# A change to a kernel

A Trainium2 kernel in raw Bass. Each change is traced through the code before it is run; then its result is given, and at the end why.

## The inputs

From the reference program:

~~~python
D_MODEL = 1024
BATCH = 1
SEQ = 128
DEPTH = 2
DEC_BATCH = 1
DEC_SEQ = 1024
PAST_LEN = 128
GRID_W = 64
EPS = 1e-6
CHUNK = 64
Q_BLOCK = 128
MLA_HEADS = 4
Q_LORA = 256
KV_LORA = 128
NOPE_DIM = 64
ROPE_DIM = 32
MLA_V_DIM = 64
ROPE_BASE = 10000.0
MLA_SCALE = (NOPE_DIM + ROPE_DIM) ** -0.5
GLA_HEADS = 4
GLA_DK = 64
GLA_DV = 64
GLA_GATE_RANK = 16
GLA_TAU = 16.0
GDN_HEADS = 8
GDN_DK = 64
GDN_DV = 64
CONV_W = 3
N_EXPERTS = 16
EXPERT_FF = 1024
EC_CAPACITY = 2
MLA_W = MLA_HEADS * MLA_V_DIM
GLA_QK = GLA_HEADS * GLA_DK
GLA_W = GLA_HEADS * GLA_DV
GDN_QK = GDN_HEADS * GDN_DK
GDN_W = GDN_HEADS * GDN_DV
MIX_W = MLA_W + GLA_W + GDN_W
IN_SIZES = (Q_LORA, KV_LORA, ROPE_DIM,
            GLA_QK, GLA_QK, GLA_W, 2 * GLA_GATE_RANK, GLA_W,
            GDN_QK, GDN_QK, GDN_W, GDN_W, 2 * GDN_HEADS, 2 * GDN_HEADS)
IN_DIM = sum(IN_SIZES)
kernel_name = 'hybrid_mla_gla_gdn_ec_flow_step'
~~~

The reference program's inputs, by name, type and shape:

~~~text
x_prompt: float32 [1, 128, 1024]
x_sample: float32 [1, 1024, 1024]
cache_ckv: float32 [1, 2, 128, 128]
cache_krope: float32 [1, 2, 128, 32]
state_gla: float32 [1, 2, 2, 4, 64, 64]
state_gdn: float32 [1, 2, 2, 8, 64, 64]
c: float32 [1, 1024]
c_ctx: float32 [1024]
w_in: float32 [2, 1024, 3552]
mla_q_norm: float32 [2, 256]
mla_wq_b: float32 [2, 256, 384]
mla_kv_norm: float32 [2, 128]
mla_wkv_b: float32 [2, 128, 512]
gla_wg: float32 [2, 2, 16, 256]
gla_bg: float32 [2, 2, 256]
gla_out_norm: float32 [2, 64]
gdn_conv: float32 [2, 3, 1536]
gdn_a_log: float32 [2, 2, 8]
gdn_dt_bias: float32 [2, 2, 8]
gdn_out_norm: float32 [2, 64]
w_out: float32 [2, 1024, 1024]
w_mod: float32 [2, 1024, 6144]
b_mod: float32 [2, 6144]
sandwich_norms: float32 [2, 4, 1024]
w_router: float32 [2, 1024, 16]
w_e1: float32 [2, 16, 1024, 1024]
w_e3: float32 [2, 16, 1024, 1024]
w_e2: float32 [2, 16, 1024, 1024]
~~~

## The kernel

This version passes the check below. Parts that the changes do not touch are left out, as marked.

~~~python
from contextlib import ExitStack, contextmanager
import numpy as np
import concourse.bass as bass
from concourse import mybir
F32 = mybir.dt.float32
I32 = mybir.dt.int32
U32 = mybir.dt.uint32
ALU = mybir.AluOpType
ACT = mybir.ActivationFunctionType
AX = mybir.AxisListType
P = 128
D = 1024
# ... lines 13 to 18 left out
TILES = ROWS // P
# ... lines 20 to 26 left out
H_GLA, GK = 4, 64
RANK = 16
TAU = 16.0
H_GDN = 8
GQ = H_GLA * GK
DQ = H_GDN * GK
IN_DIM = 3552
C_QLAT, C_KVLAT, C_KROPE = 0, 256, 384
C_GQ, C_GK, C_GV, C_GLR, C_GZ = 416, 672, 928, 1184, 1216
C_DQ, C_DK, C_DV, C_DZ, C_DB, C_DA = 1472, 1984, 2496, 3008, 3520, 3536
# ... lines 37 to 41 left out
CAP = CAP_S + CAP_P
# ... lines 43 to 59 left out
    def sb(self, name, shape, dt=F32):
        return self.ctx.enter_context(self.nc.sbuf_tensor(f"{self.name}_{name}_{self.layer}", shape, dt))
    def ps(self, name, shape, dt=F32):
        return self.ctx.enter_context(self.nc.psum_tensor(f"{self.name}_{name}_{self.layer}", shape, dt))
    def sem(self, name):
        s = self.ctx.enter_context(self.nc.semaphore(f"{self.name}_{name}_{self.layer}"))
        self.sems.append(s)
        if not name.endswith("_steps"):
            self.shared(len(self.sems)).sem_inc(s, 1)
        return s
# ... lines 70 to 77 left out
        st = Stage(nc, name, ctx, layer)
# ... lines 79 to 107 left out
COLS = [[(C_KVLAT, 160), (C_GLR, 32), (C_DB, 32)], [(C_DQ, 512)], [(C_DK, 512)], [(C_DV, 512)], [(C_GQ, 512)],
        [(C_GV, 256), (C_GZ, 256)], [(C_DZ, 512)], [(C_QLAT, 256)]]
WIDE = 4 * 512
# ... lines 111 to 121 left out
def front(nc, T, B, l):
# ... lines 123 to 128 left out
    GB, GL = 2 * H_GDN, 2 * GQ
# ... lines 130 to 145 left out
    with stage(nc, "front", l) as st:
# ... lines 147 to 150 left out
        c0 = st.sb("c0", [P, TILES, 224])
# ... lines 152 to 157 left out
        logit, absl, la = st.sb("logit", [P, GL]), st.sb("absl", [P, GL]), st.sb("la", [P, 2, GL])
# ... lines 159 to 164 left out
        gates, alog, dt = st.sb("gates", [P, TILES, 2 * GB]), st.sb("alog", [P, GB]), st.sb("dt", [P, GB])
# ... lines 166 to 178 left out
        turned = tr[:, 0:4, :].rearrange("p (s b) (k c) -> p s (b k) c", s=2, c=P)
# ... lines 180 to 202 left out
        gate_in, squared, yrs_l, scaled_v, added_l = (st.sem(x) for x in ("gate_in", "squared", "yrs_l", "scaled_v", "added_l"))
# ... lines 204 to 208 left out
        with st.block() as block:
            @block.sync
            def _(sp):
# ... lines 212 to 228 left out
                def store_mod(n):
                    sp.wait_ge(row_done, 4 * (n - own_rows) + 5)
                    for q in range(4):
                        c = n * WIDE + q * 512
                        dst = T["mod"][:, c:c + 512] if n < 3 else T["mod_next"][:, q * 512:(q + 1) * 512]
                        sp.dma_start(dst, row[quad2(q), :]).then_inc(mod_out, 16)
                def load_tables(i):
                    rows = T["mod"] if i or not residual else T["mod_next"]
# ... lines 237 to 241 left out
                def load_wide(i):
# ... lines 243 to 245 left out
                    if n < 3:
                        src = wmod[:, k, n * WIDE:(n + 1) * WIDE]
                    else:
                        src = T["w_mod"][l + 1].rearrange("(k p) n -> p k n", p=P)[:, k, 0:WIDE]
# ... lines 250 to 274 left out
                def store_conv(i):
# ... lines 276 to 280 left out
                    dst = T["qkv"][3 * g * P:(3 * g + 3) * P, p * 512:(p + 1) * 512].rearrange("(t p) c -> p t c", p=P)
# ... lines 282 to 532 left out
            def _(act):
                own, step = asem, Steps()
                win = T["w_in"][l].rearrange("(k p) n -> p k n", p=P)
                def evict(n, t):
# ... lines 537 to 541 left out
                    else:
# ... lines 543 to 546 left out
                        gates = {C_GZ: 256, C_DZ: 0}.get(COLS[n][-1][0], size)
# ... lines 548 to 647 left out
            def _(dve):
# ... lines 649 to 737 left out
                def key_step(j):
# ... lines 739 to 767 left out
                    if 2 <= j <= TILES + 1:
# ... lines 769 to 772 left out
                        dve.scalar_tensor_tensor(la[:, t % 2], logit[:], 0.0, absl[:], ALU.min, ALU.subtract).then_inc(own, step())
                        dve.wait_ge(own, step.n)
                        dve.tensor_scalar(la[:, t % 2], la[:, t % 2], 1.0 / TAU, None, ALU.mult).then_inc(la_v, 1)
# ... lines 776 to 795 left out
                def head_norms(i):
# ... lines 797 to 804 left out
                    dve.tensor_tensor(y, y, hss[:].unsqueeze(2).to_broadcast([P, 3 * H_GDN, GK]), ALU.mult).then_inc(y_done, 1)
# ... lines 806 to 813 left out
CH = 64
GROUPS = 5
KEYS_W = 10 * P
def scan(nc, T, B, l):
    H, G, PR = H_GDN, H_GLA, H_GDN // 2
    chunks = [2, 4, 4, 4, 4]
    first = [0, 2, 6, 10, 14]
# ... lines 821 to 838 left out
    with stage(nc, "scan", l) as st:
        beta, la = st.sb("beta", [P, 2, 32]), st.sb("la", [P, 2, 32])
        qk = st.sb("qk", [P, 4, 2 * DQ])
# ... lines 842 to 845 left out
        PM = st.sb("PM", [P, 32, CH])
        A = st.sb("A", [P, 2, 32, CH])
        TT = st.sb("TT", [P, 32, CH])
        nwT = st.sb("nwT", [P, 2, 2, 8, CH])
# ... lines 850 to 856 stand in the diff
        sdec = st.sb("sdec", [P, 2, PR, GK])
        od = st.sb("od", [P, 2, H, GK])
        gin = st.sb("gin", [P, 2, 3 * GQ])
        E, Ei = st.sb("E", [P, 2, GQ]), st.sb("Ei", [P, 2, GQ])
        el = st.sb("el", [P, 2, 2, 2])
        gT = st.sb("gT", [P, 2, 4, P])
        gA = st.sb("gA", [P, 2, 4, CH])
        SG = st.sb("SG", [P, 2, 2, 2, GK])
        og = st.sb("og", [P, 2, 2, G, GK])
# ... lines 866 to 889 left out
        qk_in, gl_in, s_in = (st.sem(x) for x in ("qk_in", "gl_in", "s_in"))
        gate_in, v_in = ([st.sem(f"{x}{i}") for i in range(2)] for x in ("gate_in", "v_in"))
        small_p, kT_p, qT_p, D_p, G_p, X_p, Z_p, w_p, u_p = (st.sem(x) for x in (
            "small_p", "kT_p", "qT_p", "D_p", "G_p", "X_p", "Z_p", "w_p", "u_p"))
        ws_p, kv_p, av_p, gg_p, gT_p, gA_p, gV_p, gQ_p = (st.sem(x) for x in (
# ... lines 895 to 901 stand in the diff
        od_out = [st.sem("od_out0"), st.sem("od_out1")]
        og_out = [st.sem("og_out0"), st.sem("og_out1")]
# ... lines 904 to 906 left out
        half = lambda i: slice(i * CH, (i + 1) * CH)
        quad = lambda i: slice(i * 32, (i + 1) * 32)
        before, after = [quad(0), quad(3)], [quad(1), quad(2)]
        late_cols = [slice(32, 64), slice(0, 32)]
# ... lines 911 to 916 stand in the diff
                def rows(name, d, at, n, c0, c1):
# ... lines 918 to 963 stand in the diff
# ... lines 964 to 966 left out
                for t0, n in ((0, 1), (1, TILES - 1)):
                    r = proj_row(t0)
                    sp.dma_start(latents[:, t0:t0 + n], T["proj"][r:r + n * P, 0:QL].rearrange("(t p) c -> p t c", p=P)).then_inc(lat_in, 16)
# ... lines 970 to 1008 left out
# ... lines 1009 to 1022 stand in the diff
                    x = la[:, g % 2, 0:n]
                    pe.matmul(pA[:, 3, 0:n], cumB, x, start=True, stop=True)
                    pe.matmul(pA[:, 3, 32:32 + n], strB, x, start=True, stop=True)
                    for a in range(2):
                        mm = pe.matmul(pA[half(a), 3, 64:64 + n], B.ones[:, 0:CH], RD[:, a].rearrange("p m d r -> p (m d r)")[:, 0:n], start=True, stop=True)
                    mm.then_inc(small_p, 1)
# ... lines 1029 to 1035 stand in the diff
                        pe.wait_ge(eg_a, g + 2)
                    for j in range(8):
                        mm = pe.transpose(pA[:, 2 * i + j // 4, (j % 4) * P:(j % 4 + 1) * P], qk[:, 2 * i + j // 4, DQ + (j % 4) * P:DQ + (j % 4 + 1) * P], ident)
                    mm.then_inc(kT_p, 1)
                def turn_queries(g, i):
                    pe.wait_ge(kT_a, halves[g][i] + 2)
# ... lines 1042 to 1050 left out
                def grams(g, m):
# ... lines 1052 to 1055 left out
                    else:
                        pe.wait_ge(P_v, 2 * (first[g] + m - 2) + 3)
# ... lines 1058 to 1062 left out
                                               kq[half(a), 0:2 + s:1 + s, 4 * m + r, half(d)], start=True, stop=True)
# ... lines 1064 to 1070 stand in the diff
                            b = 16 * i + j
                            mm = pe.matmul(pA[after[d], i, 32 * j:32 * j + 32], PM[before[d], b, late_cols[d]], NB[before[d], b, :], start=True, stop=True)
                    mm.then_inc(X_p, 1)
# ... lines 1074 to 1080 stand in the diff
                            mm = pe.matmul(pA[before[d], 2 + i, 32 * j:32 * j + 32], NB[after[d], b, :], TT[after[d], b, late_cols[d]], start=True, stop=True)
                    mm.then_inc(Z_p, 1)
                def weights(g, i):
                    h = halves[g][i]
# ... lines 1085 to 1091 stand in the diff
                    for j in range(8):
                        for d in range(2):
                            for a in range(2):
                                b = 16 * i + 2 * j + a
                                mm = pe.matmul(pA[half(a), d, j * CH:(j + 1) * CH], Rk[half(d), b, :], TT[half(d), b, :], start=True, stop=True)
                    mm.then_inc(w_p, 1)
                def values(g, i):
# ... lines 1099 to 1105 stand in the diff
                        for d in range(2):
                            mm = pe.matmul(pA[half(d), 2 + j // 8, (j % 8) * CH:(j % 8 + 1) * CH], TT[half(d), 16 * i + j, :], v[half(d), g % 2, 2 * i + j // 8, j % 8, :], start=True, stop=True)
                    mm.then_inc(u_p, 1)
                def read_state(g, m):
                    c, s, n = first[g] + m, g % 2, min(g, 1)
                    if m == 0:
                        pe.wait_ge(w_a, halves[g][-1] + 2)
                        pe.wait_ge(u_a, halves[g][-1] + 2)
                        pe.wait_ge(kend_l, first[g] + chunks[g] + 1)
# ... lines 1115 to 1143 left out
                def first_latents(j):
                    def bank(name, t):
                        i = turn[name, t]
                        if i >= 2:
                            pe.wait_ge(taken, i)
                        return ring[:, i % 2, :]
                    if 0 <= j - 1 < TILES:
                        t = j - 1
                        pe.wait_ge(taken, turn["latent", t] + 2)
                        pe.wait_ge(wq_v, 3)
                        b = bank("project", t)
                        for k in range(2):
                            mm = pe.matmul(b[:, 0:H_MLA * QD], qlT[:, k, :], wq[:, k, :], start=k == 0, stop=k == 1)
                        mm.then_inc(made, 1)
                    if j < TILES:
                        pe.wait_ge(lat_in, 33)
                        b = bank("latent", j)
                        for k in range(2):
                            mm = pe.transpose(b[:, k * P:(k + 1) * P], latents[:, j, k * P:(k + 1) * P], ident)
                        mm.then_inc(made, 1)
                    if 0 <= j - 2 < TILES:
                        t = j - 2
                        pe.wait_ge(qa_v, t + 2)
                        b = bank("queries", t)
                        for h in range(H_MLA):
                            mm = pe.transpose(b[:, h * P:(h + 1) * P], qa[:, t % 2, h, :], ident)
                        mm.then_inc(made, 1)
# ... lines 1171 to 1206 left out
                def attend(i):
                    if i % 2 or i == 0:
                        scores((i + 1) // 2)
# ... lines 1210 to 1216 stand in the diff
                        pe.wait_ge(sg_v, 2 * h + 1)
                    pe.matmul(pA[:, 0, :], cumB, E[:].rearrange("p m c -> p (m c)"), start=True, stop=True)
# ... lines 1219 to 1250 left out
                def gla_state(g, h, m):
                    n = min(h, 1)
                    if m == 0:
                        pe.wait_ge(gV_a, h + 2)
                        if h == 1:
                            pe.wait_ge(s_in, 129)
                    pe.wait_ge(sg_v, 2 * h + m + 1)
                    for r in range(2):
                        for d in range(2):
                            for a in range(2):
                                mm = pe.matmul(pA[half(d), 2 + a, (2 * m + r) * CH:(2 * m + r + 1) * CH], gT[half(a), 0, 2 * m + r, half(d)], SG[half(a), n, d, r, :], start=True, stop=True)
                    mm.then_inc(gQ_p, 1)
                for k in range(-1, GROUPS):
                    g = k + 1
                    at = starts[g]
                    if g == GROUPS:
# ... lines 1267 to 1271 left out
                        attend(at + 8)
# ... lines 1273 to 1280 stand in the diff
                        turn_queries(g, 0)
                        first_latents(2)
# ... lines 1283 to 1301 left out
                        gla_state(g, h, 1)
# ... lines 1303 to 1310 stand in the diff
                        write_state(k, 0)
# ... lines 1312 to 1385 left out
            def _(act):
                def small(g):
                    n = chunks[g] * H
                    act.wait_ge(small_p, g + 2)
                    act.activation(eg[:, g % 2, :, 0:n], pA[:, 3, 0:96].rearrange("p (a b) -> p a b", b=32)[:, :, 0:n], ACT.Exp).then_inc(eg_a, 1)
                def two_banks(i):
                    return pA[:, 2 * i:2 * i + 2, :].rearrange("p b c -> p (b c)")
                def turned(g, i, which, made, done):
                    act.wait_ge(made, halves[g][i] + 2)
                    act.activation(kq[:, which, 8 * i:8 * i + 8, :].rearrange("p j c -> p (j c)"), two_banks(i), ACT.Copy).then_inc(done, 1)
# ... lines 1396 to 1398 left out
                def gla_gates(h):
                    act.wait_ge(gg_p, h + 2)
                    act.activation(E[:].rearrange("p m c -> p (m c)"), pA[:, 0, :], ACT.Exp).then_inc(ge_a, 1)
# ... lines 1402 to 1405 left out
                    act.activation(gT[:].rearrange("p a j c -> p (a j c)"), two_banks(1), ACT.Copy).then_inc(gT_a, 1)
# ... lines 1407 to 1413 stand in the diff
                    for d in range(2):
                        q = after[d]
                        act.activation(NB[q, 16 * i:16 * i + 16, :].rearrange("p b c -> p (b c)"), pA[q, i, :], ACT.Copy).then_inc(X_a, 1)
                def merged_z(g, i):
                    act.wait_ge(Z_p, halves[g][i] + 2)
                    for d in range(2):
                        q = before[d]
                        act.activation(TT[q, 16 * i:16 * i + 16, late_cols[d]], pA[q, 2 + i, :].rearrange("p (b c) -> p b c", c=32), ACT.Copy, scale=-1.0).then_inc(Z_a, 1)
# ... lines 1422 to 1432 left out
                def first_latents(j):
                    if 0 <= j - 1 < TILES:
                        t = j - 1
                        if t:
                            act.wait_ge(qa_v, t + 1)
                        i = turn["project", t]
                        act.wait_ge(made, i + 2)
                        act.activation(q.rearrange("p h e -> p (h e)"), ring[:, i % 2, 0:H_MLA * QD], ACT.Copy).then_inc(taken, 1)
                    if j < TILES:
                        i = turn["latent", j]
                        act.wait_ge(made, i + 2)
                        act.activation(qlT.rearrange("p k c -> p (k c)"), ring[:, i % 2, 0:QL], ACT.Copy).then_inc(taken, 1)
                    if 0 <= j - 2 < TILES:
                        t = j - 2
                        i = turn["queries", t]
                        act.wait_ge(made, i + 2)
                        if t >= 2:
                            act.wait_ge(q_out[t % 2], 16 * (t // 2) + 1)
                        act.activation(qst[:, t % 2], ring[:, i % 2, :], ACT.Copy).then_inc(taken, 1)
                        act.wait_ge(taken, i + 2)
                        act.dma_start(T["qT"][:, :, t * P:(t + 1) * P].rearrange("h p c -> p h c"), qst[:, t % 2].rearrange("p (h c) -> p h c", h=H_MLA)).then_inc(q_out[t % 2], 16)
# ... lines 1454 to 1505 left out
                for g in range(GROUPS):
# ... lines 1507 to 1514 stand in the diff
                        turned(g, 0, 1, qT_p, qT_a)
                        first_latents(2)
# ... lines 1517 to 1526 left out
                        gla_values(h)
# ... lines 1528 to 1535 stand in the diff
                            decays(g, i)
# ... lines 1537 to 1585 left out
            @block.gpsimd
# ... lines 1587 to 1600 stand in the diff
                    pool.tensor_tensor(kend[:, g % 2, 8 * m:8 * m + 8], k, wide(eg[:, g % 2, 1, 8 * m:8 * m + 8], GK), ALU.mult).then_inc(kend_l, 1)
                    pool.tensor_tensor(Rk[:, 8 * m:8 * m + 8], k, wide(eg[:, g % 2, 0, 8 * m:8 * m + 8], GK), ALU.mult).then_inc(Rk_l, 1)
                own, step = lsem, Steps()
                def substitute(lo, hi):
                    for i in range(lo, hi):
# ... lines 1606 to 1608 left out
                        pool.tensor_tensor(x, wide(Tb[:, 0:i, i], n), NB[:, i + 1:32, i].unsqueeze(1).to_broadcast([P, i, n]), ALU.mult).then_inc(own, step())
                        pool.wait_ge(own, step.n)
                        pool.tensor_tensor(Tb[:, 0:i, i + 1:32], Tb[:, 0:i, i + 1:32], x, ALU.add).then_inc(own, step())
                def mask(g, i):
                    pool.wait_ge(E_a, halves[g][i] + 2)
                    x = dec[:, 2 * i:2 * i + 2, :].rearrange("p m (h i) -> p m h i", i=CH)
                    for m in range(2):
                        pool.tensor_tensor(x[:, m], x[:, m], m64.unsqueeze(1).to_broadcast([P, H, CH]), ALU.mult).then_inc(mask_l, 1)
                spread_gates(0)
                for g in range(GROUPS):
# ... lines 1619 to 1625 left out
                    pool.wait_ge(own, step.n)
# ... lines 1627 to 1639 stand in the diff
                            ins = dve.tensor_copy(RD[half(d), a, 0:chunks[g], d, :], src[:, a])
                        ins.then_inc(RD_v, 1)
                def masked_grams(g, m):
# ... lines 1643 to 1645 left out
                    x = pA[:, 2 * (m % 2):2 * (m % 2) + 2, :].rearrange("p a (r w i) -> p a r w i", w=2, i=CH)
# ... lines 1647 to 1664 stand in the diff
                    dve.wait_ge(own, step.n)
# ... lines 1666 to 1681 stand in the diff
                        dve.wait_ge(s_in, 129)
# ... lines 1683 to 1686 left out
                    if c > 1:
                        dve.wait_ge(od_out[c % 2], 32 * (c // 2) + 1)
                    y = eg[:, s, 0, 8 * m:8 * m + 8].rearrange("p (r a) -> p a r", a=2)
                    dve.tensor_tensor(pairs(od[:, c % 2]), bank_heads(256), wide(y, GK), ALU.mult).then_inc(t1_v, 1)
# ... lines 1691 to 1699 left out
                def gla_scaled(h):
                    dve.wait_ge(ge_a, 3 * h + 4)
                    dve.scalar_tensor_tensor(E[:], gin[:, :, 0:GQ], float(GK) ** -0.5, E[:], ALU.mult, ALU.mult).then_inc(gq_v, 1)
                    dve.tensor_tensor(Ei[:], gin[:, :, GQ:2 * GQ], Ei[:], ALU.mult).then_inc(gq_v, 1)
                def gla_masked(h):
                    dve.wait_ge(gA_p, h + 2)
                    mask = m64.unsqueeze(1).unsqueeze(1).to_broadcast([P, 2, 4, CH]).bitcast(U32)
                    dve.copy_predicated(gA[:], mask, pA[:, 0:2, 0:256].rearrange("p a (j i) -> p a j i", i=CH)).then_inc(gA_v, 1)
                def gla_state(h, m):
                    n = min(h, 1)
                    dve.wait_ge(gQ_p, 2 * h + m + 2)
                    dve.wait_ge(gV_a, h + 2)
                    if h == 1 and m == 0:
                        dve.wait_ge(s_in, 129)
                    x = og[:, h % 2, m].rearrange("p (r a) e -> p a r e", a=2)
                    dve.tensor_tensor(x, x, pA[:, 2:4, 2 * m * CH:2 * (m + 1) * CH].rearrange("p a (r e) -> p a r e", e=GK), ALU.add).then_inc(own, step())
                    dve.tensor_tensor(SG[:, n], SG[:, n], pA[:, 0:2, 2 * m * CH:2 * (m + 1) * CH].rearrange("p d (r e) -> p d r e", e=GK), ALU.add).then_inc(own, step())
                    dve.wait_ge(own, step.n)
                    dve.tensor_tensor(SG[:, n], SG[:, n], wide(el[:, m].rearrange("p r d -> p d r"), GK), ALU.mult).then_inc(sg_v, 1)
                    dve.wait_ge(sg_v, 2 * h + m + 2)
# ... lines 1720 to 1723 left out
                def first_latents(j):
                    t = j - 1
                    if not 0 <= t < TILES:
                        return
                    dve.wait_ge(taken, turn["project", t] + 2)
                    if t == 0:
                        dve.wait_ge(rs_a, 2)
                    if t >= 2:
                        dve.wait_ge(made, turn["queries", t - 2] + 2)
                    s, r = t % 2, ss[:, t:t + 1]
                    dve.tensor_scalar(qa[:, s, :, 0:NOPE], q[:, :, 0:NOPE], r, None, ALU.mult).then_inc(own, step())
                    dve.tensor_scalar(qa[:, s, :, QD:P], q[:, :, NOPE:QD], r, None, ALU.mult).then_inc(own, step())
                    cos, sin = (B.rope[:, t, j, :].unsqueeze(1).to_broadcast([P, H_MLA, ROPE // 2]) for j in range(2))
                    x1, x2 = q[:, :, NOPE:QD:2], q[:, :, NOPE + 1:QD:2]
                    for j, (x, y) in enumerate(((x1, cos), (x2, sin), (x1, sin), (x2, cos))):
                        dve.scalar_tensor_tensor(qtmp[:, j], x, r, y, ALU.mult, ALU.mult).then_inc(own, step())
                    dve.wait_ge(own, step.n)
                    dve.tensor_tensor(qa[:, s, :, NOPE:QD:2], qtmp[:, 0], qtmp[:, 1], ALU.subtract).then_inc(own, step())
                    dve.tensor_tensor(qa[:, s, :, NOPE + 1:QD:2], qtmp[:, 2], qtmp[:, 3], ALU.add).then_inc(own, step())
                    dve.wait_ge(own, step.n)
                    dve.sem_inc(qa_v, 1)
# ... lines 1745 to 1767 left out
                def settle():
# ... lines 1769 to 1776 stand in the diff
                for k in range(-1, GROUPS):
# ... lines 1778 to 1790 left out
                    if g == 0:
                        query_weights()
                        for j in range(6):
# ... lines 1794 to 1803 stand in the diff
                        attend(at + 1)
# ... lines 1805 to 1807 left out
                        gla_state(h, 1)
# ... lines 1809 to 1820 stand in the diff
                        read_state(k, 1)
                        for m in range(2):
                            masked_grams(g, m)
# ... lines 1824 to 1833 stand in the diff
                        gla_masked(h)
# ... lines 1835 to 1843 left out
                    if g > 1:
# ... lines 1845 to 1855 left out
                        attend(at + 6)
# ... lines 1857 to 1872 stand in the diff
    W3 = 768
    NH = W3 // GK
    with stage(nc, "mixer", l) as st:
# ... lines 1876 to 1892 left out
        lg, at = st.ps("lg", [P, 512]), st.ps("at", [P, 512])
        c_in, w_in, r_in, gate_in = (st.sem(x) for x in ("c_in", "w_in", "r_in", "gate_in"))
# ... lines 1895 to 1904 left out
        with st.block() as block:
            @block.sync
            def _(sp):
                def load(t):
# ... lines 1909 to 1912 left out
                    for dst, src in ((o[:, s, 0:256], T["mla_out"][r:r + P, :]), (o[:, s, 256:], T["scan_f"][r:r + P, :]), (ob[:, s], T["scan_b"][r:r + P, :]),
                                     (z[:, s, 0:GQ], T["proj"][q:q + P, C_GZ:C_DQ]), (z[:, s, GQ:], T["proj"][q:q + P, C_DZ:C_DB])):
                        sp.dma_start(dst, src).then_inc(t_in[s], 16)
# ... lines 1916 to 1920 left out
                for c in range(2):
                    sp.dma_start(gate[:, c, :], T["mod"][c, 2 * D:3 * D].partition_broadcast(P)).then_inc(gate_in, 16)
                sp.dma_start(ygain[:], T["sandwich_norms"][l, 1].partition_broadcast(P)).then_inc(gate_in, 16)
# ... lines 1924 to 2138 left out
def experts(nc, T, B, l):
    RING = 4
    PER = KF // RING
    PER_BANK = 512 // CAP
    with stage(nc, "ffn", l) as st:
# ... lines 2144 to 2164 left out
        idx_done, turned, xT_done, h_prod, silu_done, h_done, yT_done = (
# ... lines 2166 to 2171 left out
        part = lambda c: acc[:, c // PER_BANK, (c % PER_BANK) * CAP:(c % PER_BANK + 1) * CAP]
# ... lines 2173 to 2412 left out
def last_residual(nc, T, B):
# ... lines 2414 to 2416 left out
    with stage(nc, "last", l) as st:
# ... lines 2418 to 2421 left out
        gate_in, squared, yrs_l, scaled_v, added_l, added_v, stored = (st.sem(x) for x in (
# ... lines 2423 to 2425 left out
        with st.block() as block:
            @block.sync
            def _(sp):
                sp.dma_start(y[:, 0], T["moe"][0:P, :]).then_inc(moe_in[0], 16)
                for c in range(2):
                    sp.dma_start(gate[:, c, :], T["mod"][c, 5 * D:6 * D].partition_broadcast(P)).then_inc(gate_in, 16)
                sp.dma_start(ygain[:], T["sandwich_norms"][l, 3].partition_broadcast(P)).then_inc(gate_in, 16)
                for t in range(1, TILES):
                    sp.dma_start(y[:, t], T["moe"][t * P:(t + 1) * P, :]).then_inc(moe_in[t], 16)
                for t in range(TILES):
# ... lines 2436 to 2439 left out
                    dst = T["y_sample"][0][(t - 1) * P:t * P, :] if t else T["y_prompt"][0]
                    sp.dma_start(dst, B.x[:, t, :]).then_inc(stored, 16)
# ... lines 2442 to 2463 left out
            def _(dve):
                own, step = dsem, Steps()
                dve.wait_ge(gate_in, 49)
# ... lines 2467 to 2477 left out
def host_constants():
# ... lines 2479 to 2486 stand in the diff
    row, col = (t // GRID_W).astype(np.float32), (t % GRID_W).astype(np.float32)
    ang = np.concatenate([row[:, None] * freqs, col[:, None] * freqs], -1)
    rope = np.stack([np.cos(ang), np.sin(ang)], 1).astype(np.float32)
    rope = np.concatenate([np.stack([np.ones((P, half)), np.zeros((P, half))], 1).astype(np.float32), rope])
    rope = np.ascontiguousarray(rope.reshape(TILES, P, 2, half).transpose(1, 0, 2, 3))
    ids = np.zeros((P, TILES + P + 2 + CH), np.float32)
# ... lines 2493 to 2499 stand in the diff
        ("new_gdn", (1, DEPTH, 2, H_GDN, GK, GK))]
SCRATCH = [("mod", (2, 6 * D)), ("mod_next", (2, 2 * D)), ("xs", (ROWS, D)), ("proj", (ROWS + 3, IN_DIM)), ("qkv", (ROWS, 3 * DQ)), ("gates", (ROWS, 32)),
           ("gla_la", (ROWS, 2 * GQ)), ("mla_out", (ROWS, 256)), ("keys", (H_MLA, P, 10 * P)), ("vals", (H_MLA, P, 10 * VD)), ("qT", (H_MLA, P, ROWS)), ("scan_f", (ROWS, 768)), ("scan_b", (ROWS, 768)),
           ("xhat", (ROWS, D)), ("affT", (E_N + 2, ROWS)), ("moe", (ROWS, D))]
def build(nc, T, last_stage=99):
    with ExitStack() as ctx:
        B = Buffers()
        sb = lambda n, s: ctx.enter_context(nc.sbuf_tensor(n, s, F32))
# ... lines 2508 to 2510 left out
        B.masks = sb("masks_sb", [P, 4, P])
        B.ident = B.masks[:, 0, :]
        B.rope = sb("rope_sb", [P, TILES, 2, ROPE // 2])
        B.ids = sb("ids_sb", [P, TILES + P + 2 + CH])
# ... lines 2515 to 2539 left out
    arrays, T = {}, {}
    for name, a in {**inputs, **host_constants()}.items():
        arrays[f"in_{name}"] = np.ascontiguousarray(a)
        T[name] = nc.dram_tensor(f"in_{name}", arrays[f"in_{name}"].shape, F32, kind="ExternalInput").ap()
    for name, shape in OUTS:
        T[name] = nc.dram_tensor(f"out_{name}", shape, F32, kind="ExternalOutput").ap()
    for name, shape in SCRATCH:
        T[name] = nc.dram_tensor(f"scratch_{name}", shape, F32, kind="Internal").ap()
# ... lines 2548 to 2550 left out
~~~

## The check

Each version is built for the chip and then run in the instruction-level simulator with its race detector on. The run must end, and the outputs must be finite and agree with the reference within bounds. A version can fail by a data race, a semaphore race, a deadlock, NaN or inf, wrong values, a read of memory that it has not written, or a refusal by the build. The simulator fills memory that was never written with NaN and refuses most reads of bytes that still belong to an earlier tile. The race detector takes semaphore waits and drains, with what follows from them, as order. Queue order serves between TensorE's matmuls and transposes, except in the row-tile case below; on another engine it does not order a compute instruction's write after an earlier compute instruction's read, whatever the distance. It also counts as data races, when nothing orders them, two engines on one PSUM bank and 32-partition quadrant, reads included; two matmuls from different row tiles of one tiling mode into one bank and quadrant; and two Pool instructions in which different Q7 cores both read or both write the same 16 partitions, the cores being counted from each operand's start partition. A wait on an engine's compute instruction covers its earlier compute instructions. Most reads of SBUF or PSUM bytes last written under another tensor's name are refused, padding included.

## Change 1, to the kernel above

~~~diff
--- before.py
+++ after.py
@@ -850,7 +850,7 @@
         NB = st.sb("NB", [P, 32, 32])
         Tb = st.sb("Tb", [P, 32, 32])
         prod = st.sb("prod", [P, 256])
-        betaT = st.sb("betaT", [P, 32])
+        betaT, odd = st.sb("betaT", [P, 32]), st.sb("odd", [P, 1])
         RD = st.sb("RD", [P, 2, 4, 2, PR])
         eg = st.sb("eg", [P, 2, 3, 32])
         S = st.sb("S", [P, 2, 2, PR, GK])
@@ -895,7 +895,7 @@
             "ws_p", "kv_p", "av_p", "gg_p", "gT_p", "gA_p", "gV_p", "gQ_p"))
         eg_a, kT_a, qT_a, E_a, X_a, Z_a, w_a, u_a, ge_a, gT_a, gV_a = (st.sem(x) for x in (
             "eg_a", "kT_a", "qT_a", "E_a", "X_a", "Z_a", "w_a", "u_a", "ge_a", "gT_a", "gV_a"))
-        nb_v, ta_v, tb_v = (st.sem(x) for x in ("nb_v", "ta_v", "tb_v"))
+        nb_v, tt_v, zero_l = (st.sem(x) for x in ("nb_v", "tt_v", "zero_l"))
         RD_v, P_v, VN_v, t1_v, s_v, o_v, gq_v, gA_v, sg_v = (st.sem(x) for x in (
             "RD_v", "P_v", "VN_v", "t1_v", "s_v", "o_v", "gq_v", "gA_v", "sg_v"))
         laM_l, mask_l, kend_l, Rk_l = (st.sem(x) for x in ("laM_l", "mask_l", "kend_l", "Rk_l"))
@@ -911,6 +911,8 @@
         pairs = lambda ap: ap.rearrange("p (r a) e -> p a r e", a=2)
         bank_heads = lambda c: pR[:, :, c:c + 256].rearrange("p a (r e) -> p a r e", e=GK)
         wide = lambda ap, n: ap.unsqueeze(ap.ndim).to_broadcast(list(ap.shape) + [n])
+        pieces = lambda n: [(0, 0, n)] + [(1, m, 1) for m in range(n)]
+        landed = lambda groups: 16 * sum(len(pieces(chunks[g])) for g in groups) + 1
         with st.block() as block:
             @block.sync
             def _(sp):
@@ -918,46 +920,49 @@
                     r = at if d == 0 else (SEQ if at < SEQ else SEQ + ROWS) - at - n
                     if name == "proj":
                         r += 1 if at < SEQ else 2
-                    src = T[name][r:r + n, c0:c1].rearrange("(m t) c -> t m c", t=CH)
-                    return src[:, ::-1, :] if d else src
+                    x = T[name][r:r + n, c0:c1]
+                    if d:
+                        return x.rearrange("(q t) c -> q t c", q=2)[:, ::-1, :]
+                    return x.rearrange("(m t) c -> t m c", t=CH)
                 def load_gates(g):
                     if g > 1:
-                        sp.wait_ge(tb_v, 2 * (g - 1) + 1)
-                    n = chunks[g] * CH
-                    for d in range(2):
-                        dst = lambda x: x[half(d), g % 2, 0:chunks[g] * H].rearrange("p (m h) -> p m h", h=H)
-                        sp.dma_start(dst(beta), rows("gates", d, first[g] * CH, n, d * H, (d + 1) * H)).then_inc(gate_in[g % 2], 16)
-                        sp.dma_start(dst(la), rows("gates", d, first[g] * CH, n, 2 * H + d * H, 3 * H + d * H)).then_inc(gate_in[g % 2], 16)
+                        sp.wait_ge(tt_v, 2 * (g - 1) + 1)
+                    for d, m, n in pieces(chunks[g]):
+                        at, c = (first[g] + m) * CH, slice(m * H, (m + n) * H)
+                        dst = lambda x: x[half(d), g % 2, c].rearrange("p (m h) -> p m h", h=H)
+                        sp.dma_start(dst(beta), rows("gates", d, at, n * CH, d * H, (d + 1) * H)).then_inc(gate_in[g % 2], 16)
+                        sp.dma_start(dst(la), rows("gates", d, at, n * CH, 2 * H + d * H, 3 * H + d * H)).then_inc(gate_in[g % 2], 16)
                 def load_qk(g):
                     if g > 0:
                         sp.wait_ge(P_v, 2 * first[g] + 1)
                         sp.wait_ge(kend_l, first[g] + 1)
                         sp.wait_ge(Rk_l, first[g] + 1)
-                    for d in range(2):
-                        sp.dma_start(qk[half(d), 0:chunks[g]], rows("qkv", d, first[g] * CH, chunks[g] * CH, 0, 2 * DQ)).then_inc(qk_in, 16)
+                    for d, m, n in pieces(chunks[g]):
+                        sp.dma_start(qk[half(d), m:m + n], rows("qkv", d, (first[g] + m) * CH, n * CH, 0, 2 * DQ)).then_inc(qk_in, 16)
                 def load_v(g):
                     if g > 1:
                         sp.wait_ge(av_p, first[g - 1] + 1)
-                    for d in range(2):
-                        dst = v[half(d), g % 2, 0:chunks[g]].rearrange("p m h e -> p m (h e)")
-                        sp.dma_start(dst, rows("qkv", d, first[g] * CH, chunks[g] * CH, 2 * DQ, 3 * DQ)).then_inc(v_in[g % 2], 16)
+                    for d, m, n in pieces(chunks[g]):
+                        dst = v[half(d), g % 2, m:m + n].rearrange("p m h e -> p m (h e)")
+                        sp.dma_start(dst, rows("qkv", d, (first[g] + m) * CH, n * CH, 2 * DQ, 3 * DQ)).then_inc(v_in[g % 2], 16)
                 def load_gla(h):
                     if h > 0:
                         sp.wait_ge(gV_p, h + 1)
-                    for d in range(2):
-                        sp.dma_start(gin[half(d)], rows("proj", d, h * P, P, C_GQ, C_GLR)).then_inc(gl_in, 16)
-                        sp.dma_start(E[half(d)], rows("gla_la", d, h * P, P, d * GQ, (d + 1) * GQ)).then_inc(gl_in, 16)
+                    for d, m, n in pieces(2):
+                        at = h * P + m * CH
+                        sp.dma_start(gin[half(d), m:m + n], rows("proj", d, at, n * CH, C_GQ, C_GLR)).then_inc(gl_in, 16)
+                        sp.dma_start(E[half(d), m:m + n], rows("gla_la", d, at, n * CH, d * GQ, (d + 1) * GQ)).then_inc(gl_in, 16)
                 def store_gdn(g, m):
                     c = first[g] + m
                     sp.wait_ge(o_v, c + 2)
                     for d in range(2):
                         dst = rows("scan_b" if d else "scan_f", d, c * CH, CH, GQ, 768)
-                        sp.dma_start(dst[:, 0, :], od[half(d), c % 2].rearrange("p h e -> p (h e)")).then_inc(od_out[c % 2], 16)
+                        sp.dma_start(dst, od[half(d), c % 2].rearrange("p h e -> p (h e)").unsqueeze(1)).then_inc(od_out[c % 2], 16)
                 def store_gla(h):
                     sp.wait_ge(sg_v, 2 * h + 3)
-                    for d in range(2):
-                        dst = rows("scan_b" if d else "scan_f", d, h * P, P, 0, GQ)
-                        sp.dma_start(dst, og[half(d), h % 2].rearrange("p m h e -> p m (h e)")).then_inc(og_out[h % 2], 16)
+                    for d, m, n in pieces(2):
+                        dst = rows("scan_b" if d else "scan_f", d, h * P + m * CH, n * CH, 0, GQ)
+                        sp.dma_start(dst, og[half(d), h % 2, m:m + n].rearrange("p m h e -> p m (h e)")).then_inc(og_out[h % 2], 16)
                 def state(name, d, a):
                     return T[name][0, l, d].rearrange("(r a) k e -> a k r e", a=2)[a]
                 load_gates(0)
@@ -1009,14 +1014,14 @@
                 sp.wait_ge(s_out, 129)
                 for i in range(2):
                     sp.wait_ge(od_out[i], 32 * 9 + 1)
-                    sp.wait_ge(og_out[i], 32 * (5 - i) + 1)
+                    sp.wait_ge(og_out[i], 48 * (5 - i) + 1)
                 for i in range(4):
                     sp.wait_ge(head_out[i], 16 * (UNITS // 4) + 1)
             @block.tensor
             def _(pe):
                 def small(g):
                     n = chunks[g] * H
-                    pe.wait_ge(gate_in[g % 2], 64 * (g // 2) + 65)
+                    pe.wait_ge(gate_in[g % 2], 2 * landed(range(g % 2, g + 1, 2)) - 1)
                     pe.wait_ge(RD_v, 2 * g + 3)
                     if g:
                         pe.wait_ge(u_a, halves[g][0] + 1)
@@ -1029,7 +1034,7 @@
                 def turn_keys(g, i):
                     h = halves[g][i]
                     if i == 0:
-                        pe.wait_ge(qk_in, 32 * g + 33)
+                        pe.wait_ge(qk_in, landed(range(g + 1)))
                         if g:
                             pe.wait_ge(w_a, h + 1)
                     else:
@@ -1064,7 +1069,7 @@
                     mm.then_inc(G_p, 1)
                 def merge_x(g, i):
                     if i == 0:
-                        pe.wait_ge(nb_v, 2 * g + 3)
+                        pe.wait_ge(nb_v, g + 2)
                         pe.wait_ge(sg_v, 2 * halves[g][-1] + 3)
                     for j in range(16):
                         for d in range(2):
@@ -1074,7 +1079,7 @@
                 def merge_z(g, i):
                     pe.wait_ge(X_a, 2 * halves[g][i] + 3)
                     if i == 0:
-                        pe.wait_ge(ta_v, 2 * g + 3)
+                        pe.wait_ge(tt_v, 2 * g + 3)
                     for j in range(16):
                         for d in range(2):
                             b = 16 * i + j
@@ -1085,7 +1090,7 @@
                     pe.wait_ge(Z_a, 2 * h + 3)
                     if i == 0:
                         pe.wait_ge(X_a, 2 * halves[g][-1] + 3)
-                        pe.wait_ge(tb_v, 2 * g + 3)
+                        pe.wait_ge(zero_l, 2 * g + 3)
                         pe.wait_ge(Rk_l, first[g] + chunks[g] + 1)
                     else:
                         pe.wait_ge(w_a, h + 1)
@@ -1099,7 +1104,7 @@
                     h = halves[g][i]
                     if i == 0:
                         pe.wait_ge(Z_a, 2 * halves[g][-1] + 3)
-                        pe.wait_ge(v_in[g % 2], 32 * (g // 2) + 33)
+                        pe.wait_ge(v_in[g % 2], landed(range(g % 2, g + 1, 2)))
                     else:
                         pe.wait_ge(u_a, h + 1)
                     for j in range(16):
@@ -1210,7 +1215,7 @@
                     else:
                         turn_prob(i // 2 - 1)
                 def gla_gates(g, h):
-                    pe.wait_ge(gl_in, 64 * h + 65)
+                    pe.wait_ge(gl_in, 96 * h + 97)
                     if h == halves[g][0]:
                         pe.wait_ge(P_v, 2 * (first[g] + chunks[g]) + 1)
                     else:
@@ -1273,8 +1278,8 @@
                         break
                     n = len(halves[g])
                     h = halves[g][0]
-                    small(g)
                     if g == 0:
+                        small(g)
                         turn_keys(g, 0)
                         first_latents(0)
                         first_latents(1)
@@ -1303,8 +1308,9 @@
                         for i in range(at + 4, starts[1]):
                             attend(i)
                     else:
-                        for i in range(n):
-                            turn_keys(g, i)
+                        turn_keys(g, 0)
+                        small(g)
+                        turn_keys(g, 1)
                         read_state(k, 0)
                         for i in range(n):
                             turn_queries(g, i)
@@ -1407,7 +1413,7 @@
                 def gla_values(h):
                     act.wait_ge(gV_p, h + 2)
                     if h > 1:
-                        act.wait_ge(og_out[h % 2], 32 * (h // 2) + 1)
+                        act.wait_ge(og_out[h % 2], 48 * (h // 2) + 1)
                     act.activation(og[:, h % 2].rearrange("p m h e -> p (m h e)"), pA[:, 2, :], ACT.Copy).then_inc(gV_a, 1)
                 def merged_x(g, i):
                     act.wait_ge(X_p, halves[g][i] + 2)
@@ -1507,8 +1513,8 @@
                     at = starts[g]
                     n = len(halves[g])
                     h = halves[g][0]
-                    small(g)
                     if g == 0:
+                        small(g)
                         turned(g, 0, 0, kT_p, kT_a)
                         first_latents(0)
                         first_latents(1)
@@ -1528,8 +1534,9 @@
                         for i in range(at + 2, starts[1]):
                             attend(i)
                     else:
-                        for i in range(n):
-                            turned(g, i, 0, kT_p, kT_a)
+                        turned(g, 0, 0, kT_p, kT_a)
+                        small(g)
+                        turned(g, 1, 0, kT_p, kT_a)
                         for i in range(n):
                             turned(g, i, 1 + g % 2, qT_p, qT_a)
                         for i in range(n):
@@ -1587,14 +1594,14 @@
             def _(pool):
                 def spread_gates(g):
                     n = chunks[g] * H
-                    pool.wait_ge(gate_in[g % 2], 64 * (g // 2) + 65)
+                    pool.wait_ge(gate_in[g % 2], 2 * landed(range(g % 2, g + 1, 2)) - 1)
                     if g:
                         pool.wait_ge(X_p, halves[g][0] + 1)
                     pool.tensor_tensor(PM[:, 0:n], wide(la[:, g % 2, 0:n], CH), m64.unsqueeze(1).to_broadcast([P, n, CH]), ALU.mult).then_inc(laM_l, 1)
                 def scaled_keys(g, m):
                     if m == 0:
                         pool.wait_ge(eg_a, g + 2)
-                        pool.wait_ge(qk_in, 32 * g + 33)
+                        pool.wait_ge(qk_in, landed(range(g + 1)))
                         if g:
                             pool.wait_ge(w_p, halves[g][0] + 1)
                     k = qk[:, m, DQ:].rearrange("p (h e) -> p h e", e=GK)
@@ -1627,13 +1634,16 @@
                     pool.sem_clear(own)
                     step.restart()
                     pool.sem_inc(sub_done, 1)
+                    pool.wait_ge(tt_v, 2 * g + 3)
+                    for d in range(2):
+                        pool.memset(TT[after[d], :, late_cols[1 - d]], 0.0).then_inc(zero_l, 1)
                     if g + 1 < GROUPS:
                         spread_gates(g + 1)
             @block.vector
             def _(dve):
                 own, step = dsem, Steps()
                 def state_gates(g):
-                    dve.wait_ge(gate_in[g % 2], 64 * (g // 2) + 65)
+                    dve.wait_ge(gate_in[g % 2], 2 * landed(range(g % 2, g + 1, 2)) - 1)
                     for d in range(2):
                         src = la[half(d), g % 2, 0:chunks[g] * H].rearrange("p (m r a) -> p a m r", r=PR, a=2)
                         for a in range(2):
@@ -1647,18 +1657,16 @@
                     y = pairs(dec[:, m, :].rearrange("p (h i) -> p h i", i=CH))
                     dve.tensor_tensor(pairs(PM[:, 8 * m:8 * m + 8]), x[:, :, :, 0, :], y, ALU.mult).then_inc(P_v, 1)
                     dve.tensor_tensor(pairs(A[:, g % 2, 8 * m:8 * m + 8]), x[:, :, :, 1, :], y, ALU.mult).then_inc(P_v, 1)
-                def block_in(g, quads):
-                    if quads[0] == 0:
-                        dve.wait_ge(P_v, 2 * (first[g] + chunks[g]) + 1)
-                        if g:
-                            dve.wait_ge(nb_v, 2 * g + 1)
-                            dve.wait_ge(ta_v, 2 * g + 1)
-                            dve.wait_ge(tb_v, 2 * g + 1)
-                        dve.transpose(betaT[:], beta[:, g % 2, :]).then_inc(own, step())
-                    for q in quads:
-                        c = 32 * (q % 2)
-                        out = NB[quad(q)] if q < 2 else NB[quad(q)].rearrange("p r j -> p j r")
-                        dve.transpose(out, PM[quad(q), :, c:c + 32].rearrange("p b i -> p i b")).then_inc(own, step())
+                def block_in(g):
+                    dve.wait_ge(P_v, 2 * (first[g] + chunks[g]) + 1)
+                    if g:
+                        dve.wait_ge(nb_v, g + 1)
+                        dve.wait_ge(tt_v, 2 * g + 1)
+                    for out, c in ((NB, 0), (Tb, 32)):
+                        dve.transpose(out[:], PM[:, :, c:c + 32].rearrange("p b i -> p i b")).then_inc(own, step())
+                    dve.transpose(betaT[:], beta[:, g % 2, :]).then_inc(own, step())
+                    dve.wait_ge(own, step.n)
+                    dve.copy_predicated(NB[:], odd[:].unsqueeze(2).to_broadcast([P, 32, 32]).bitcast(U32), Tb[:]).then_inc(own, step())
                 def block_scaled():
                     dve.wait_ge(own, step.n)
                     dve.scalar_tensor_tensor(NB[:], NB[:], -1.0, wide(betaT[:], 32), ALU.mult, ALU.mult).then_inc(own, step())
@@ -1666,16 +1674,12 @@
                     dve.tensor_tensor(Tb[:], NB[:].rearrange("p r c -> p c r"), wide(betaT[:], 32), ALU.mult).then_inc(own, step())
                     dve.wait_ge(own, step.n)
                     dve.tensor_copy(Tb[:].rearrange("p c r -> p (c r)")[:, 0:32 * 32:33], betaT[:]).then_inc(sub_in, 1)
-                solved = lambda q: (Tb[quad(q)].rearrange("p c i -> p i c"), Tb[quad(q)])[::1 if q < 2 else -1]
                 def inverse_for_x(g):
                     dve.wait_ge(sub_done, g + 2)
-                    for q in (0, 3):
-                        rows, cols = solved(q)
-                        dve.transpose(NB[quad(q)].rearrange("p b c -> p c b"), cols).then_inc(nb_v, 1)
-                def inverse(q, done):
-                    c = 32 * (q % 2)
-                    rows, cols = solved(q)
-                    dve.transpose(TT[quad(q), :, c:c + 32].rearrange("p b i -> p i b"), rows).then_inc(done, 1)
+                    dve.transpose(NB[:].rearrange("p b c -> p c b"), Tb[:]).then_inc(nb_v, 1)
+                def inverse():
+                    for cols in late_cols:
+                        dve.transpose(TT[:, :, cols].rearrange("p b i -> p i b"), Tb[:].rearrange("p c i -> p i c")).then_inc(tt_v, 1)
                 def read_state(g, m):
                     c, s, n = first[g] + m, g % 2, min(g, 1)
                     if g == 1 and m == 0:
@@ -1769,8 +1773,12 @@
                     dve.wait_ge(own, step.n)
                     dve.sem_clear(own)
                     step.restart()
-                for x in (TT[:], RD[:], gA[:], beta[:, 0, 16:], PM[:, 16:]):
+                for x in (RD[:], gA[:], beta[:, 0, 16:], PM[:, 16:]):
                     dve.memset(x, 0.0).then_inc(own, step())
+                dve.memset(odd[:], 0.0).then_inc(own, step())
+                dve.wait_ge(own, step.n)
+                for part in (1, 3):
+                    dve.memset(odd[quad(part)], 1.0).then_inc(own, step())
                 dve.memset(S[:, 0], 0.0).then_inc(own, step())
                 dve.memset(SG[:, 0], 0.0).then_inc(own, step())
                 settle()
@@ -1794,10 +1802,11 @@
                             first_latents(j)
                         for m in range(2):
                             masked_grams(g, m)
-                        for j in range(4):
-                            block_in(g, (j,))
-                            first_latents(6 + j)
+                        block_in(g)
+                        first_latents(6)
                         block_scaled()
+                        for j in range(7, 10):
+                            first_latents(j)
                         gla_scaled(h)
                         attend(at)
                         gla_masked(h)
@@ -1809,12 +1818,9 @@
                         for i in range(at + 4, at + 12):
                             attend(i)
                         inverse_for_x(g)
-                        inverse(1, ta_v)
-                        inverse(2, ta_v)
+                        inverse()
                         attend(at + 12)
                         attend(at + 13)
-                        inverse(0, tb_v)
-                        inverse(3, tb_v)
                     else:
                         read_state(k, 0)
                         write_state(k, 0)
@@ -1824,10 +1830,9 @@
                         write_state(k, 1)
                         for m in range(2, chunks[g]):
                             masked_grams(g, m)
-                        block_in(g, (0, 1))
+                        block_in(g)
+                        block_scaled()
                         attend(at + (g == 1))
-                        block_in(g, (2, 3))
-                        block_scaled()
                         gla_scaled(h)
                     if g == 1:
                         attend(at + 3)
@@ -1857,16 +1862,10 @@
                         gla_masked(h)
                         attend(at + 8)
                     if g:
+                        gla_state(h, 0)
+                        gla_state(h, 1)
                         inverse_for_x(g)
-                        gla_state(h, 0)
-                        inverse(1, ta_v)
-                        if g > 1:
-                            inverse(2, ta_v)
-                        gla_state(h, 1)
-                        if g == 1:
-                            inverse(2, ta_v)
-                        inverse(0, tb_v)
-                        inverse(3, tb_v)
+                        inverse()
                         attend(at + (13 if g == 1 else 10))
                     settle()
 def mixer_output(nc, T, B, l):
@@ -2479,8 +2478,9 @@
     j, i = np.arange(P)[:, None], np.arange(P)[None, :]
     up_b = (j >= i).astype(np.float32)
     same = j // CH == i // CH
-    masks = np.stack([np.eye(P, dtype=np.float32), up_b, (same & np.where(j < CH, j <= i, j >= i)).astype(np.float32),
-                      (same & np.where(j < CH, j > i, j < i)).astype(np.float32)], 1)
+    order = lambda p: np.where(p < CH, p, (p + 32) % CH)
+    masks = np.stack([np.eye(P, dtype=np.float32), up_b, (same & (order(j) <= order(i))).astype(np.float32),
+                      (same & (order(j) > order(i))).astype(np.float32)], 1)
     half = ROPE // 2
     freqs = (ROPE_BASE ** (-np.arange(0, half, 2, dtype=np.float32) / half)).astype(np.float32)
     t = np.arange(DEC)
@@ -2493,7 +2493,7 @@
     ids[:, :TILES] = np.arange(ROWS).reshape(TILES, P).T
     ids[:, TILES:TILES + P] = np.arange(P)[None, :]
     ids[:, TILES + P:TILES + P + 2] = np.arange(P)[:, None] // CH == np.arange(2)[None, :]
-    ids[:, TILES + P + 2:] = np.where(j < CH, j <= np.arange(CH), j - CH >= np.arange(CH))
+    ids[:, TILES + P + 2:] = np.where(j < CH, j <= np.arange(CH), (j + 32) % CH <= (np.arange(CH) + 32) % CH)
     return {"masks": masks, "rope": rope, "ids": ids}
 OUTS = [("y_prompt", (1, SEQ, D)), ("y_sample", (1, DEC, D)), ("new_ckv", (1, DEPTH, SEQ, KVL)),
         ("new_krope", (1, DEPTH, SEQ, ROPE)), ("new_gla", (1, DEPTH, 2, H_GLA, GK, GK)),
~~~

### Trace

**1. Hunks**
1. New SBUF tile `odd` [P,1].
2. Semaphores `ta_v`, `tb_v` become `tt_v`, `zero_l`.
3. Helpers `pieces`, `landed`.
4. `rows` for d=1 returns `(q t) c -> q t c`, q=2, with t reversed. Loads and `store_gla` split per chunk. `load_gates` waits on `tt_v`. `store_gdn` passes the whole `dst`.
5. Final `og_out` wait becomes 48 per h; the PE `gate_in` wait uses `landed`.
6. PE waits change: `qk_in`, `nb_v`, `tt_v`, `zero_l`, `v_in`, `gl_in`.
7. PE order for g>0: `turn_keys(g,0)`, `small(g)`, `turn_keys(g,1)`.
8. ACT: `og_out` count, and the same reorder.
9. Pool: new counts, two `TT` memsets on `zero_l`.
10. DVE: `block_in` transposes 128 partitions into `NB` and `Tb`, then `copy_predicated` by `odd`. `inverse_for_x` is one transpose; `inverse` is two.
11. The initial `TT` memset goes; `odd` is set; DVE calls are reordered.
12. Host masks and `ids` use `order`.

**2. DMA counts.** `pieces(n)` has n+1 entries: 3 for g=0, 5 otherwise.
- `qk_in`: 49, 129, and 16·23+1=369 at g=4.
- `gate_in`, two DMAs per piece: g=0 gives 2·49−1=97=6·16+1; g=1 gives 161; g=2 gives 2·129−1=257=16·16+1.
- `v_in`: 49, 81, 129.
- `gl_in`: 6 DMAs per h, so 96h+97.
- `og_out`: 48 per h; nine values of h split 5 and 4, matching `48*(5-i)+1`.

Each wait equals the full total issued by then. `load_gates(g+2)` is held by `tt_v ≥ 2(g+1)+1`, which follows both `inverse` transposes of g, so it cannot fill an earlier count.

**3. Backward layout.** The source is [2,32,c] and the SBUF side [64,1,c], with equal element counts. Within half 1, partition 32q+t holds time 32q+31−t. Backward order therefore runs partitions 32..63, then 0..31, which `order = (p+32) % 64` reproduces (p=96 gives 0, p=64 gives 32). Chunk address: for g=1, m=0, `at`=128 and r=SEQ+ROWS−128−64, the last chunk of the sample, so chunks are reversed too. Stores use the same `rows`, which inverts the map. `before=[quad 0, quad 3]` fits: quadrant 3 is processed first. How `dma_start` pairs the unequal dims is not printed.

**4. `tt_v`, `nb_v`, `zero_l`.** With base 1, `nb_v` is g+2 after group g, and `tt_v` and `zero_l` are 2g+3. `merge_x`, `merge_z`, `weights` and `block_in` (`g+1`, `2g+1` for the previous group) wait on exact totals.

**5. `odd` and `block_in`.** `odd` is zeroed, waited on, set to 1.0 on quadrants 1 and 3, then `settle()` waits. In `block_in` quadrants 0 and 2 keep columns 0:32 and quadrants 1 and 3 take columns 32:64, equal to the old `c = 32*(q%2)`. `dve.wait_ge(own, step.n)` orders the transposes before `copy_predicated`, and `block_scaled` opens with a wait before it overwrites `Tb`. All three SBUF operands start at partition 0. The mask is 4-byte, bitcast to U32. Earlier reads of `Tb` by `inverse(g-1)` are covered by `tt_v ≥ 2g+1`. Pool's writes to `Tb` precede `sub_done`, waited on in `inverse_for_x(g-1)`. The wait that orders `NB` after `merge_z(g-1)` lies in the `masked_grams` chain, whose wait lines (1643 to 1645) are left out.

**6. Contents of `TT`.** `inverse` writes columns 32:64 and 0:32 on all 128 partitions, so removing the initial memset leaves no unwritten byte. The diagonal blocks are q0 0:32, q1 32:64, q2 0:32, q3 32:64. `merged_z` writes q0 32:64 and q3 0:32. The remaining blocks, q1 0:32 and q2 32:64, are `after[d], late_cols[1-d]`, the regions Pool zeroes. `merge_z` reads q1 32:64 and q2 0:32, disjoint from them. `weights` waits on `zero_l`; `values` follows it on TensorE and is covered by that wait. The two memsets sit on partitions 32..63 and 64..95, different 16-partition groups, so the Q7 rule is not met.

**7. Is the new `TT` write ordered after the reads of g−1?** `inverse()` has no wait itself. It follows `inverse_for_x` (`sub_done ≥ g+2`) and `block_in(g)` (`P_v` of all grams of g). On TensorE `grams(g)` comes after `read_state(k,0)`, which waits `w_a` and `u_a` for the last half of g−1, and so after `weights` and `values`. The Pool memsets of g−1 precede `weights(g-1)` by `zero_l`, so that order closes as well.

**8. Deadlock through the Pool wait?** Pool increments `sub_done`, then waits for `tt_v ≥ 2g+3`. DVE reaches `inverse` after `gla_state(h,0)`, `gla_state(h,1)` and `sub_done`. Those need `gQ_p` from TensorE, which `merge_x` follows through `sg_v ≥ 2h+3`, so they come before anything waiting on `zero_l`. `spread_gates(g+1)` is merely later and serves `laM_l` for g+1. At g=0, `attend(at+12)` now follows `inverse`, an earlier release. No cycle shows.

**9. Reordered `turn_keys(g,0)`.** It writes `pA` banks 0 and 1 and waits on `qk_in` and `w_a ≥ h+1`, the last `weights` evacuation from banks 0 and 1. It loses the waits of `small`: `gate_in`, `RD_v`, and `u_a ≥ halves[g][0]+1`. `values` uses banks 2 and 3, so `u_a` is not needed. `merged_x` reads of banks 0 and 1 precede `weights` by `X_a`. `small(g)` writes bank 3 after `u_a`. `turn_keys(g,1)` writes banks 2 and 3 after `eg_a ≥ g+2`. While ACT reads banks 0 and 1, TensorE writes bank 3: different banks. Is ACT's `kq` write newly early? It was covered through `small_p`; it is now covered by `kT_p`, which follows every earlier TensorE read, `grams(g-1)` included. Other readers of `kq` lie in lines 1115 to 1143, left out.

**10. Values of the backward solve.** The old code swapped (r, j) for q≥2, because backward blocks were triangular the other way. With t reversed inside each quadrant, partition order equals processing order, so all quadrants share the forward form. The masks `same & order(j) <= order(i)` and `m64` use the same `order`; j=96, column 32 gives 0 ≤ 0. GLA uses `cumB`, `m64` and the same `rows`. How `el` is formed is in lines left out.

**11. Moved `block_scaled` and `first_latents`.** `first_latents(6)` waits on `own`, and steps 7 to 9 follow `block_scaled`, whose last copy reads `betaT` and signals `sub_in`. In `block_in` the predicated copy increments `own`, so counts stay consistent. `load_gates(g)` overwrites `beta` and `la` of g−2 after `tt_v`, which follows their readers as `tb_v` did by the step 7 chain.

**12. Forecast.** No printed line gives a fault; counts, `TT` coverage and bank use close. The riskiest new access is Pool's memset on `TT` beside the full-width `inverse` writes, closed by `pool.wait_ge(tt_v, 2 * g + 3)` and `pe.wait_ge(zero_l, 2 * g + 3)`. Residual risks are the unequal DMA shapes, the left-out forming of `el`, and a hidden race after the reorder. A pass is expected.

Verdict before the run: it passes the check (chance of passing: 62 in 100).

### Result

The version failed with a data race.

~~~text
RaceCondition: Serialization hazard (Pool instruction with Q7 core 0 writing SBUF partitions 32-47 then Pool instruction with Q7 core 2 writing SBUF partitions 32-47): the earlier instruction is Pool instruction #103 and engine Pool is only synchronized with Pool instructions through #102 when the current instruction issues; two Q7 cores both reading, or both writing, the same 16 SBUF partitions at the same time can corrupt data and hang the Pool engine (seen on trn2 hardware). Make the Pool engine wait for the earlier instruction's completion before it issues the current one.
Earlier instruction:
I-9089 :  PL Memset wait:S[scan_tt_v_0]>=3 out=[dt.float32@scan_TT_0_set+65536:[[2048, 32], [64, 32], [1, 32]]] mode=Const constant=0  update:S[scan_zero_l_0]++1
Current instruction:
I-9093 :  PL TensorTensor wait:S[scan_X_p_0]>=2 out=[dt.float32@scan_PM_0_set:[[2048, 128], [1, 2048]]] in=[dt.float32@scan_la_0_set+32:[[64, 128], [1, 32], [0, 64]], dt.float32@ids_sb_set+139:[[203, 128], [0, 32], [1, 64]]] op=AluOpType.mult  update:S[scan_laM_l_0]++1
~~~

## Trying a fix

The message pairs the first new Pool memset, #103, with `spread_gates(1)`, which writes `PM`. Offset 65536 over a row of 2048 is partition 32, so the memset's core 0 writes 32-47. The `PM` product starts at partition 0, so its core 2 writes 32-47. Pool is synchronized only through #102, because its waits on `own`, `tt_v` and `X_p` do not cover #103. The change put the memsets directly before `spread_gates(g + 1)`. Step 6 compared the two memsets only with each other. The second one has the same slip: its cores 0 and 1 write 64-95, which belong to cores 4 and 5 in the product. Pool must wait for both before its next full-width instruction; a wait right after the loop also serves the last group.

~~~diff
--- before.py
+++ after.py
@@ -1638,4 +1638,5 @@
                     for d in range(2):
                         pool.memset(TT[after[d], :, late_cols[1 - d]], 0.0).then_inc(zero_l, 1)
+                    pool.wait_ge(zero_l, 2 * g + 3)
                     if g + 1 < GROUPS:
                         spread_gates(g + 1)
~~~

`zero_l` starts at 1 and gains two per group, so `2 * g + 3` is the full count after both memsets of group g. Inside the Block only Pool increments it, and the next increments follow this wait, so it neither deadlocks nor races. The memsets themselves need nothing more than `tt_v`. The remaining risk is a later fault that this early stop hid: the backward layout's values, or a bank race after the reorder from group 1 on. Chance of passing: 83 in 100.

The patched version passed the check.

The pass confirms that the missing order on Pool was the only fault the check met. It does not show by itself that the second memset, which the message does not name, needs the wait, as one wait serves both; the patched version was not run on a chip. The patch cures the fault by real order and gives up only the overlap of the memsets with `spread_gates(g + 1)`. After the last group no Pool compute instruction of this stage follows, so the wait protects none there.

## Why change 1 failed

The check's description gives the deciding rule: Pool's queue order does not separate different Q7 cores on the same 16 partitions, and the cores are counted from each operand's start partition. Different tensors are no defence. Before the change no memset stood there, and `spread_gates(g + 1)` followed `pool.wait_ge(own, step.n)`, which covered the earlier Pool work. The message reports harm on trn2.

The trace in hindsight. Step 6 went wrong: "The two memsets sit on partitions 32..63 and 64..95, different 16-partition groups, so the Q7 rule is not met." That holds for the two memsets against each other, but it was taken to close the rule for Pool. Step 8 did see the next Pool instruction, called `spread_gates(g+1)` "merely later", and tested it only for deadlock.

The printed code showed the pair: `after` is `[quad(1), quad(2)]`, while `PM[:, 0:n]` starts at partition 0.

Step 12 is false in "No printed line gives a fault": its two closing waits order the memsets against DVE and TensorE, not against Pool. The semaphore counts of steps 2 and 4 recount correctly. The residual risks that step 12 lists, the DMA shapes, `el` and a race after the reorder, did not show as faults in the patched version's run.

To carry over. When a change adds or moves a Pool instruction, count the Q7 cores of each operand from its start partition and compare them with those of the Pool instructions before and after it. Where different cores both read or both write the same 16 partitions, whatever the tensors, look for a Pool wait between the two that covers the earlier one's completion.
